# A change to a kernel

A Trainium2 kernel in raw Bass. Each change is traced through the code before it is run; then its result is given, and at the end why.

## The inputs

From the reference program:

~~~python
D_MODEL = 1024
BATCH = 1
SEQ = 1024
DEPTH = 1
DEC_BATCH = 8
DEC_SEQ = 1
PAST_LEN = 4096
PAGE_SIZE = 128
MIX_WIDTH = 2 * D_MODEL
GROUP_WIDTH = MIX_WIDTH // 4
POOL_WINDOWS = (2, 4, 8, 16)
POOL_GC = GROUP_WIDTH // len(POOL_WINDOWS)
POOL_BUF = max(POOL_WINDOWS) - 1
ML_HEADS = 4
ML_DK = GROUP_WIDTH // ML_HEADS
ML_DV = GROUP_WIDTH // ML_HEADS
ML_CHUNK = 128
SB_HEADS = 8
SB_DIM = GROUP_WIDTH // SB_HEADS
SB_BLOCK = 128
N_MEM = 256
MEM_HEADS = 4
MEM_DIM = GROUP_WIDTH // MEM_HEADS
EPS = 1e-6
IN_SPLITS = (GROUP_WIDTH, GROUP_WIDTH,
             GROUP_WIDTH, GROUP_WIDTH, GROUP_WIDTH, ML_HEADS, ML_HEADS, GROUP_WIDTH, GROUP_WIDTH,
             GROUP_WIDTH, GROUP_WIDTH, GROUP_WIDTH, GROUP_WIDTH,
             GROUP_WIDTH, GROUP_WIDTH)
IN_COLS = sum(IN_SPLITS)
SPLIT_POINTS = tuple(int(s) for s in np.cumsum(IN_SPLITS)[:-1])
kernel_name = "hymba_pool_mlstm_stickbreak_memxattn_step"
~~~

The reference program's inputs, by name, type and shape:

~~~text
x_prompt: float32 [1, 1024, 1024]
x_sample: float32 [8, 1, 1024]
mem_prompt: float32 [1, 256, 1024]
state_pool_buf: float32 [1, 8, 15, 512]
state_mlstm_C: float32 [1, 8, 4, 128, 128]
state_mlstm_n: float32 [1, 8, 4, 128]
state_mlstm_m: float32 [1, 8, 4]
cache_sb_k: float32 [1, 320, 128, 8, 64]
cache_sb_v: float32 [1, 320, 128, 8, 64]
cache_mem_k: float32 [1, 8, 256, 4, 128]
cache_mem_v: float32 [1, 8, 256, 4, 128]
page_table: int32 [8, 32]
norm_pre: float32 [1, 1024]
norm_post: float32 [1, 1024]
w_in: float32 [1, 1024, 6664]
pool_w: float32 [1, 4, 128, 128]
pool_scale: float32 [1, 512]
mlstm_gate_bias: float32 [1, 2, 4]
mlstm_norm: float32 [1, 512]
sb_logit_bias: float32 [1, 8]
mem_norm: float32 [1, 1024]
w_mem_kv: float32 [1, 1024, 1024]
w_out: float32 [1, 2048, 1024]
~~~

## The kernel

This version passes the check below. Parts that the changes do not touch are left out, as marked.

~~~python
from contextlib import ExitStack, contextmanager
import concourse.bass as bass
from concourse import mybir
ALU = mybir.AluOpType
ACT = mybir.ActivationFunctionType
AXX = mybir.AxisListType.X
F32 = mybir.dt.float32
F32R = mybir.dt.float32r
I32 = mybir.dt.int32
P = 128
DM = 1024
KT = DM // P
T = 1024
NB = 8
# ... lines 15 to 17 left out
GT = GW // P
TB = T // P
# ... lines 20 to 39 left out
def stage(nc):
    before = nc.snapshot_sems()
    with ExitStack() as ctx:
        yield ctx
    nc.clear_and_free_semaphores(nc.allocated_since(before))
    nc.all_engine_barrier()
class Signal:
    def __init__(self, ctx, nc, name, per, unit=1):
        self.sem = nc.alloc_semaphore(name)
        self.per, self.unit = per, unit
    def credit(self, engine):
        engine.sem_inc(self.sem, self.per * self.unit)
    def at(self, i, n):
        passes = i + 1 if self.unit == 1 else i
        return passes * (self.per * self.unit) + n * self.unit
# ... lines 55 to 63 left out
    def __init__(self, ctx, nc, tag, tiles, slots, xh, xl, banks, width=CH, chunks=3):
        sb = lambda name, dt: ctx.enter_context(nc.sbuf_tensor(f"{tag}_{name}", [P, slots, KT, P], dt))
        self.nc, self.tiles, self.slots, self.xh, self.xl, self.banks = nc, tiles, slots, xh, xl, banks
        self.chunks, self.width = chunks, width
        self.raw, self.hi, self.lo = sb("w_raw", F32), sb("w_hi", F32R), sb("w_lo", F32R)
        uses = [len(range(s, tiles, slots)) for s in range(slots)]
        self.landed = [Signal(ctx, nc, f"{tag}_w_landed{s}", uses[s], 16) for s in range(slots)]
        self.hi_ready = Signal(ctx, nc, f"{tag}_w_hi_ready", tiles)
        self.lo_ready = Signal(ctx, nc, f"{tag}_w_lo_ready", tiles)
        self.projected = Signal(ctx, nc, f"{tag}_projected", self.chunks * tiles)
        self.taken = Signal(ctx, nc, f"{tag}_taken", self.chunks * tiles)
# ... lines 75 to 78 left out
        earlier = [t for t in range(j) if t % self.slots == s] or \
                  [t - self.tiles for t in range(self.tiles) if t % self.slots == s]
        return j - earlier[-1]
    def load(self, sp, i, j, columns):
        prev = j - self.reach(j)
        sp.wait_ge(self.hi_ready.sem, self.hi_ready.at(i, prev + 1))
        sp.wait_ge(self.lo_ready.sem, self.lo_ready.at(i, prev + 1))
        sp.dma_start(self.raw[:, j % self.slots, :, :], columns).then_inc(self.landed[j % self.slots].sem, 16)
# ... lines 87 to 112 left out
    def take(self, act, i, j, out, func, scale=1.0):
# ... lines 114 to 118 left out
    def __init__(self, ctx, nc, tag, memory, gates, xh, xl, banks, memory_banks, width=CH, chunks=3):
        sb = lambda name, slots, dt: ctx.enter_context(nc.sbuf_tensor(f"{tag}_{name}", [P, slots, KT, P], dt))
        self.nc, self.memory, self.gates, self.width, self.chunks = nc, memory, gates, width, chunks
        self.xh, self.xl, self.banks, self.memory_banks = xh, xl, banks, memory_banks
        self.raw, self.hi, self.lo = sb("w_raw", 1, F32), sb("w_hi", 2, F32R), sb("w_lo", 2, F32R)
        sem = lambda name: nc.alloc_semaphore(f"{tag}_{name}")
        self.landed, self.hi_ready, self.lo_ready = sem("w_landed"), sem("w_hi_ready"), sem("w_lo_ready")
        self.memory_landed = (sem("m_landed0"), sem("m_landed1"))
        self.projected, self.loading = sem("projected"), sem("w_loading")
        self.taken, self.gated = sem("taken"), sem("gated")
# ... lines 129 to 135 left out
        before = sum(g < j for g in self.gates)
# ... lines 137 to 140 left out
    def load(self, sp, j, columns):
        first = 2 if j < self.memory else self.memory + 1
        if j >= first:
            earlier = j - 1 if j < self.memory else j
            sp.wait_ge(self.hi_ready, earlier)
            sp.wait_ge(self.lo_ready, earlier)
        sp.sem_inc(self.loading, 1)
        if j < self.memory:
            sp.dma_start(self.memory_raw[:, j % 2], columns).then_inc(self.memory_landed[j % 2], 16)
        else:
            sp.dma_start(self.raw[:, 0], columns).then_inc(self.landed, 16)
# ... lines 152 to 166 left out
        hi, lo = self.hi[:, j % 2], self.lo[:, j % 2]
# ... lines 168 to 185 left out
    def take(self, act, j, c, out, func, scale=1.0):
        act.wait_ge(self.projected, self.made(j) + c + 1)
        self.nc.scalar.activation(out, self.bank(j, c), func, scale=scale).then_inc(self.taken, 1)
class Shared:
    def __init__(self, ctx, nc, k):
        sb = lambda name, shape: ctx.enter_context(nc.sbuf_tensor("c_" + name, shape, F32))
        self.tiles = [(name, h) for h in range(MLH) for name in ("MK", "MV")]
        self.memory = len(self.tiles)
        self.tiles += [("V", 0), ("K", 0), ("Q", 0)]
        for i in range(GT - 1):
            self.tiles += [("K", i + 1), ("G", i), ("Q", i + 1), ("V", i + 1)]
        self.tiles += [("G", GT - 1)]
        self.tile_of = {t: j for j, t in enumerate(self.tiles)}
        self.kT, self.qT, self.vT = sb("kT", [P, 2, NT]), sb("qT", [P, 2, NT]), sb("vT", [P, NT])
        self.page_A = sb("page_A", [P, 1, NPG, SBH])
        self.stream = TileStream(ctx, nc, "c", self.memory, [self.tile_of["G", i] for i in range(GT)], k.xh, k.xl,
                                 k.bank[0:2], k.bank[6:8])
        self.keys = PagedScores(ctx, nc, k, "cp", 0, GT, 4, k.bank[7], self.page_A)
        self.first_columns = {"K": C_K, "Q": C_Q, "V": C_V, "G": C_G}
# ... lines 205 to 214 left out
    sb = lambda name, shape, dt=F32: ctx.enter_context(nc.sbuf_tensor("n_" + name, shape, dt))
    sem = lambda name: nc.alloc_semaphore("n_" + name)
# ... lines 217 to 223 left out
    rows, normed = sb("rows", [P, R, DM]), sb("normed", [P, R, DM])
# ... lines 225 to 227 left out
    gain_in, rows_in = (sem("gain_in0"), sem("gain_in1")), [sem(f"rows_in{s}") for s in range(R)]
    sum_done, ln_done, rstd_done = sem("sum_done"), sem("ln_done"), sem("rstd_done")
    normed_done, turned, hi_done, lo_done = sem("normed_done"), sem("turned"), sem("hi_done"), sem("lo_done")
    w_query_in, x_new_ready, q_summed, q_scaled, q_out = (sem(n) for n in ("w_query_in", "x_new_ready", "q_summed", "q_scaled", "q_out"))
    m_turned, m_tok, m_out, sending = sem("m_turned"), sem("m_tok"), (sem("m_out0"), sem("m_out1")), sem("m_sending")
# ... lines 233 to 281 left out
            def statistics(r):
                n, s = row_tiles[r][1], r % R
                act.wait_ge(rows_in[s], 16 * (r // R + 1))
                if r >= R:
                    act.wait_ge(turned, 2 * (r - R) + 2)
                nc.scalar.activation(normed[0:n, s, :], rows[0:n, s, :], ACT.Square,
                                     accum_out=stat[0:n, 0, r:r + 1]).then_inc(sum_done, 1)
                act.wait_ge(sum_done, r + 1)
                nc.scalar.activation(stat[0:n, 1, r:r + 1], stat[0:n, 0, r:r + 1], ACT.Ln,
                                     scale=1.0 / DM, bias=k.eps[0:n, :]).then_inc(ln_done, 1)
                act.wait_ge(ln_done, r + 1)
                nc.scalar.activation(stat[0:n, 2, r:r + 1], stat[0:n, 1, r:r + 1], ACT.Exp,
                                     scale=-0.5).then_inc(rstd_done, 1)
# ... lines 295 to 439 left out
def stick_breaking_prompt(nc, ctx, k, c_shared):
    sb = lambda name, shape, dt=F32: ctx.enter_context(nc.sbuf_tensor("c_" + name, shape, dt))
    sem = lambda name: nc.alloc_semaphore("c_" + name)
# ... lines 443 to 445 left out
    bias = keys.bias
    k_tok, v_tok = sb("k_tok", [P, TB, P]), sb("v_tok", [P, TB, P])
    mix = sb("mix", [P, NT])
# ... lines 449 to 461 left out
    piece = lambda g: (g // NU,) + pieces[g % NU]
# ... lines 463 to 473 left out
    gate_open, gated = sem("gate_open"), stream.gated
    y_taken, mix_out, new_kept = sem("y_taken"), (sem("mix_out0"), sem("mix_out1")), sem("new_kept")
    v_out, new_out, k_out, sending, storing = sem("v_out"), sem("new_out"), sem("k_out"), sem("sending"), sem("storing")
# ... lines 477 to 484 left out
    with nc.Block() as block:
# ... lines 486 to 537 left out
        def _(act):
# ... lines 539 to 561 left out
            def sigmoids(n):
# ... lines 563 to 571 left out
                nc.scalar.activation(A[:, n % RA, 0:w], Z[h][:, 0:w], ACT.Sigmoid,
                                     bias=bias[:, 2 * i + h:2 * i + h + 1]).then_inc(sig_ready, 1)
# ... lines 574 to 698 left out
        def _(pool):
            values.setup_pool(pool)
            def store(i, half):
                pool.wait_ge(y_taken, 2 * i + half + 1)
                pool.sem_inc(storing, 1)
                columns = slice(half * W, (half + 1) * W)
                pool.dma_start(k.mix_dram[i + 2 * GT, :, columns], mix[:, columns]).then_inc(mix_out[half], 16)
# ... lines 706 to 717 left out
        def _(pe):
# ... lines 719 to 747 left out
            def weigh(g):
# ... lines 749 to 756 left out
                for b in reversed(range(blocks)):
                    for h in range(2):
                        hs = slice(SBD * h, SBD * (h + 1))
                        last = nc.tensor.matmul(Y[hs, (q % KB) * P:(q % KB + 1) * P], v_tok[:, c * KB + b, hs],
                                                AT[:, (2 * g + h) % RT, b * P:(b + 1) * P],
                                                start=diagonal(q, c) and b == blocks - 1, stop=c == 0 and b == 0,
                                                skip_group_check=True)
# ... lines 764 to 803 left out
def constants(nc, ctx, k):
    sb = lambda name, shape, dt=F32: ctx.enter_context(nc.sbuf_tensor(name, shape, dt))
# ... lines 806 to 812 left out
    k.fold = sb("fold", [P, NB])
    k.eps = sb("eps", [P, 1])
    k.EPS_SET, k.IDENT_SET = 1, 3
    def fill(pool):
        filled = k.filled
        nc.gpsimd.memset(k.eps[:], EPS).then_inc(filled, 1)
# ... lines 819 to 822 left out
        for tile, value in ((k.from_here, 1.0), (k.ones, 1.0), (masked, 0.0),
                            (k.up_to, 0.0), (k.ones512, 1.0), (k.fold, 0.0)):
# ... lines 825 to 832 left out
        for g in range(4):
            nc.gpsimd.affine_select(out=k.fold[:], in_=k.fold[:], compare_op=ALU.not_equal, fill=1.0, base=-32 * g,
                                    pattern=[[-1, NB]], channel_multiplier=1).then_inc(filled, 1)
            pool.wait_ge(filled, 13 + g)
# ... lines 837 to 843 stand in the diff
    proj = Projection(ctx, nc, "d", 4, 2, k.xh, k.xl, k.bank[0:2])
    UNITS, UB = TB // 2, 2
    UT = UB * P
# ... lines 847 to 851 left out
    top, total, inv = sb("top", [P, 2, UB]), sb("total", [P, 2, UB]), sb("inv", [P, 2, UB])
# ... lines 853 to 867 left out
    scale_all, scale = sb("scale_all", [P, MLH]), sb("scale", [P, 1])
# ... lines 869 to 878 left out
    tables_set, scale_in, sending, bufs_moved = sem("tables_set"), sem("scale_in"), sem("sending"), sem("bufs_moved")
# ... lines 880 to 885 left out
    new_step, new_exp, new_back, new_taken = S("new_step", 4), S("new_exp", 1), S("new_back", 1), S("new_taken", 1)
    new_weighted, new_gated = S("new_weighted", 1), S("new_gated", 1)
# ... lines 888 to 892 left out
    with nc.Block() as block:
        @block.sync
        def _(sp):
# ... lines 896 to 909 left out
            for i in range(MLH):
                load_values(i, 0, 4)
                sp.wait_ge(new_weighted.sem, new_weighted.at(i, 0))
                sp.sem_inc(sending, 1)
                sp.dma_start(cache[:].rearrange("p b m d -> p (b m) d"),
                             k.cache_mem_k[:, :, bass.ds(i * P, P)]).then_inc(keys_in.sem, 16)
                sp.wait_ge(pool_done.sem, pool_done.at(i, 0))
                sp.sem_inc(sending, 1)
                sp.dma_start(pool_w[:], k.pool_w[:, bass.ds(i, 1), :].rearrange("p a d -> p (a d)")).then_inc(small_in.sem, 16)
                sp.dma_start(buf_rows[:], k.state_pool.rearrange("b r c -> (b r) c")[:, bass.ds(i * P, P)]).then_inc(small_in.sem, 16)
# ... lines 920 to 923 left out
                sp.sem_inc(sending, 1)
                sp.dma_start(cache[:].rearrange("p b m d -> p (b m) d"),
                             k.cache_mem_v[:, :, bass.ds(i * P, P)]).then_inc(values_in.sem, 16)
                load_values(i, 8, 10)
                load_tile(i + 1, 0)
# ... lines 929 to 934 stand in the diff
            n = 0
            for value, dst in [(1.0 / (t + 1), inv_count[:, :, t:t + 1]) for t in range(PAD)] + \
# ... lines 937 to 944 left out
            d_free.credit(pool)
            a_free.credit(pool)
            written.credit(pool)
            paged.setup_pool(pool)
            for i in range(MLH):
                pool.wait_ge(u_rows.sem, u_rows.at(i, 1))
                pool.sem_inc(sending, 1)
                pool.dma_start(k.pool_prompt[:, bass.ds(i * P, P)], out_rows[0:POOL_BUF, :]).then_inc(out_done.sem, 16)
                pool.dma_start(k.pool_sample[:, POOL_BUF - 1, bass.ds(i * P, P)], out_rows[POOL_BUF:NO, :]).then_inc(out_done.sem, 16)
                pool.wait_ge(out_done.sem, out_done.at(i, 2))
                pool.sem_inc(written.sem, 1)
# ... lines 956 to 961 left out
        def _(act):
# ... lines 963 to 965 left out
            for i in range(MLH):
                def exponent(n):
# ... lines 968 to 971 left out
                    for b in range(UB):
                        last = nc.scalar.activation(prob[:, s, b, :], pair(SC[s])[:, b, :], ACT.Exp,
                                                    bias=top[:, s, b:b + 1], accum_out=total[:, s, b:b + 1])
# ... lines 975 to 990 left out
                nc.scalar.activation(new_prob[:], B7[0:NB, 0:NMEM], ACT.Exp, bias=new_top[:],
                                     accum_out=new_total[:]).then_inc(new_exp.sem, 1)
# ... lines 993 to 1000 left out
        def _(dve):
# ... lines 1002 to 1008 left out
            for i in range(MLH):
# ... lines 1010 to 1028 left out
                def gated(half):
# ... lines 1030 to 1115 left out
                new_mix = lambda group: k.new_mix[:, bass.ds(i + group * GT, 1), :].rearrange("p a b -> p (a b)")
# ... lines 1117 to 1213 left out
def mlstm_gates(nc, ctx, k):
    sb = lambda name, shape, dt=F32: ctx.enter_context(nc.sbuf_tensor("g_" + name, shape, dt))
    sem = lambda name: nc.alloc_semaphore("g_" + name)
    proj = Projection(ctx, nc, "g", 1, 1, k.xh, k.xl, k.bank[0:3])
    G = 2 * MLH
    R = MLH * TB
# ... lines 1220 to 1231 left out
    new_out = sb("new_out", [NB, 3, MLH])
# ... lines 1233 to 1351 left out
    sb = lambda name, shape, dt=F32: ctx.enter_context(nc.sbuf_tensor("b_" + name, shape, dt))
    S = lambda name, per, unit=1: Signal(ctx, nc, "b_" + name, per, unit)
    sem = lambda name: nc.alloc_semaphore("b_" + name)
# ... lines 1355 to 1357 left out
    rows = sb("rows", [P, 3, T])
    new_rows = sb("new_rows", [P, 3, NB])
# ... lines 1360 to 1370 left out
    mix = sb("mix", [P, NT])
    den, h, sq = sb("den", [P, NT]), sb("h", [P, NT]), sb("sq", [P, NT])
    gain_all, gain = sb("gain_all", [P, MLH]), sb("gain", [P, 1])
# ... lines 1374 to 1380 left out
    small_in, sending, loading = sem("small_in"), sem("sending"), sem("loading")
# ... lines 1382 to 1393 left out
    h_ready, sq_ready, sq_summed, ln_done, rstd_ready = S("h_ready", 4), S("sq_ready", 1), S("sq_summed", 1), S("ln_done", 1), S("rstd_ready", 1)
    normed, mixed = S("normed", 1), S("mixed", 1)
# ... lines 1396 to 1704 left out
class PagedScores:
    PAIRS = NPG // 2
    def __init__(self, ctx, nc, k, tag, first, count, ring, sums, weights):
        sb = lambda name, shape, dt=F32: ctx.enter_context(nc.sbuf_tensor(f"{tag}_{name}", shape, dt))
        S = lambda name, per, unit=1: Signal(ctx, nc, f"{tag}_{name}", per, unit)
        self.nc, self.k, self.first, self.count, self.ring, self.SUMS = nc, k, first, count, ring, sums
        self.A = weights
        self.keys = sb("keys", [P, ring, 2, GW])
        self.page_ids, self.bias, self.q = sb("page_ids", [1, NB * NPG], I32), sb("page_bias", [P, SBH]), sb("q", [P, GW])
        self.z, self.soft, self.L = sb("page_z", [P, 2, SBH, NPG]), sb("page_soft", [P, SBH, NPG]), sb("page_L", [P, SBH, NPG])
        self.inclusive, self.total = self.soft, self.L
        self.loaded, self.sending = nc.alloc_semaphore(f"{tag}_page_loaded"), nc.alloc_semaphore(f"{tag}_page_sending")
# ... lines 1717 to 1719 left out
        self.scaled, self.z_ready, self.biased = S("scaled", NP), S("z_ready", NP), S("biased", 1)
        self.abs_done, self.exp_done, self.ln_done = S("page_abs", 1), S("page_exp", 1), S("page_ln", 1)
# ... lines 1722 to 1807 left out
class PagedValues:
    PAIRS = NPG // 2
    def __init__(self, ctx, nc, k, tag, first, count, ring, partial, weights):
        sb = lambda name, shape, dt=F32: ctx.enter_context(nc.sbuf_tensor(f"{tag}_{name}", shape, dt))
        S = lambda name, per, unit=1: Signal(ctx, nc, f"{tag}_{name}", per, unit)
        self.nc, self.k, self.first, self.count, self.ring, self.PARTIAL, self.A = nc, k, first, count, ring, partial, weights
        self.values, self.y_rows, self.own = sb("values", [P, ring, 2, GW]), sb("y_rows", [P, GW]), sb("own", [P, GW])
        sem = lambda name: nc.alloc_semaphore(f"{tag}_{name}")
        self.tables, self.cleared, self.spread = sem("own_tables"), sem("page_cleared"), sem("own_spread")
        self.sending = sem("values_sending")
        NP = self.PAIRS
        self.V_in = [S(f"values_in{s}", 2 * NP // ring, 16) for s in range(ring)]
        self.weighed, self.rows_taken = S("weighed", NP), S("rows_taken", 1)
        self.gather_done, self.kept = S("gather_done", 1), S("y_kept", 1)
# ... lines 1822 to 1837 left out
    def setup_vector(self, dve):
# ... lines 1839 to 1841 left out
        self.nc.vector.memset(self.PARTIAL[:, :], 0.0).then_inc(self.cleared, 1)
    def setup_tensor(self, pe):
        for s in (self.weighed, self.gather_done):
            s.credit(pe)
        pe.wait_ge(self.cleared, 2)
    def load_values(self, queue, i, r, page_ids):
# ... lines 1848 to 1851 left out
        queue.sem_inc(self.sending, 1)
        for e in range(2):
            queue.dma_start(self.values[:, s, e, :], self.k.cache_v[bass.ds(pages[e] * PAGE, PAGE), :]).then_inc(self.V_in[s].sem, 16)
    def weigh(self, pe, i, r):
# ... lines 1856 to 1860 left out
        for t in (r, r + 1):
            for e in range(2):
                p = 2 * t + e
                g = 32 * (p % 4)
                last = self.nc.tensor.matmul(self.PARTIAL[g:g + SBH, :], self.A[:, i % self.A.shape[1], p, :],
                                             self.values[:, t % self.ring, e, :], start=(p < 4), stop=(p >= NPG - 4),
                                             skip_group_check=True)
# ... lines 1868 to 1878 left out
                                         start=True, stop=True)
        last.then_inc(self.gather_done.sem, 1)
    def keep(self, dve, i):
# ... lines 1882 to 1993 stand in the diff
                    act.wait_ge(new_act, 1)
                nc.scalar.activation(new_tmp[:], FOLDED[h][0:NB, :], ACT.Square, accum_out=new_sq[:, h:h + 1]).then_inc(new_act, 1)
            act.wait_ge(new_step, 3)
# ... lines 1997 to 2113 stand in the diff
        ("n_prompt", (1, 1, MLH, DK)), ("n_sample", (1, NB, MLH, DK)),
        ("m_prompt", (1, 1, MLH)), ("m_sample", (1, NB, MLH)),
        ("k_prompt", (1, 1, T, SBH, SBD)), ("k_sample", (1, NB, 1, SBH, SBD)),
        ("v_prompt", (1, 1, T, SBH, SBD)), ("v_sample", (1, NB, 1, SBH, SBD)),
        ("mem_k", (1, 1, NMEM, MLH, DK)), ("mem_v", (1, 1, NMEM, MLH, DK)))
class Operands:
    def __init__(self, nc, ins, outs):
# ... lines 2121 to 2124 left out
        self.x_by_block = ins["x_prompt"].rearrange("a (r p) d -> p (a r) d", p=P)
        self.x_sample = ins["x_sample"].rearrange("b t d -> (b t) d")
        self.w_in, self.w_mem, self.w_out = (ins[n].rearrange("o (k p) c -> p (o k) c", p=P)
                                             for n in ("w_in", "w_mem_kv", "w_out"))
# ... lines 2129 to 2142 left out
        self.mix_dram = scratch("mix", [4 * GT, P, T])
        self.cache_mem_k, self.cache_mem_v = (ins[n].rearrange("o b (m p) h d -> p (o b m) (h d)", p=P)
                                              for n in ("cache_mem_k", "cache_mem_v"))
        self.y_by_block = outs["y_prompt"].rearrange("a (r p) d -> p (a r) d", p=P)
        self.y_sample = outs["y_sample"].rearrange("b t d -> (b t) d")
# ... lines 2148 to 2158 left out
def build(nc, ins, outs):
    k = Operands(nc, ins, outs)
    with ExitStack() as ctx:
        sb = lambda name, shape, dt=F32: ctx.enter_context(nc.sbuf_tensor(name, shape, dt))
        k.bank = [ctx.enter_context(nc.psum_tensor(f"bank{n}", [P, 512], F32)) for n in range(8)]
        constants(nc, ctx, k)
        k.new_mix = sb("new_mix", [P, 4 * GT, NB])
        k.y_new = sb("y_new", [P, GT, NB])
        normed = ctx.enter_context(ExitStack())
        k.mem_kT = normed.enter_context(nc.sbuf_tensor("mem_kT", [P, MLH, NMEM], F32))
        k.mem_v_tok = normed.enter_context(nc.sbuf_tensor("mem_v_tok", [P, MLH, NMEM // P, P], F32))
        k.xh, k.xl = (normed.enter_context(nc.sbuf_tensor(name, [P, KT, NT], F32R)) for name in ("xh", "xl"))
        with stage(nc) as both:
            shared = Shared(both, nc, k)
            with stage(nc) as inner:
                k.filled = nc.alloc_semaphore("constants_filled")
                first_stage(nc, inner, k, shared)
            with stage(nc) as inner:
                stick_breaking_prompt(nc, inner, k, shared)
        k.page_A = normed.enter_context(nc.sbuf_tensor("page_A", [P, NB - GT, NPG, SBH], F32))
        with ExitStack() as gates:
            k.a_col = gates.enter_context(nc.sbuf_tensor("a_col", [P, MLH * TB], F32))
            k.n_old = gates.enter_context(nc.sbuf_tensor("n_old", [P, MLH, NB], F32))
            with stage(nc) as inner:
# ... lines 2183 to 2193 stand in the diff
    from concourse.bass_utils import run_bass_kernel_spmd
    nc = bacc.Bacc("TRN2", target_bir_lowering=False, num_devices=1)
    arrays = {name: np.ascontiguousarray(a) for name, a in inputs.items()}
    ins = {name: nc.dram_tensor(name, a.shape, mybir.dt.from_np(a.dtype), kind="ExternalInput").ap()
           for name, a in arrays.items()}
    outs = {name: nc.dram_tensor("out_" + name, shape, F32, kind="ExternalOutput").ap() for name, shape in OUTS}
# ... lines 2200 to 2202 left out
~~~

## The check

Each version is built for the chip and then run in the instruction-level simulator with its race detector on. The run must end, and the outputs must be finite and agree with the reference within bounds. A version can fail by a data race, a semaphore race, a deadlock, NaN or inf, wrong values, a read of memory that it has not written, or a refusal by the build. The simulator fills memory that was never written with NaN and refuses most reads of bytes that still belong to an earlier tile.

## Change 1, to the kernel above

~~~diff
--- before.py
+++ after.py
@@ -837,7 +837,7 @@
         nc.gpsimd.tensor_copy(k.ident_r[:], k.ident[:]).then_inc(filled, 1)
         nc.gpsimd.tensor_copy(k.masked_r[:], masked[:]).then_inc(filled, 1)
     k.fill = fill
-def memory_and_pooling(nc, ctx, k):
+def memory_and_pooling(nc, ctx, k, output_start):
     sb = lambda name, shape, dt=F32: ctx.enter_context(nc.sbuf_tensor("d_" + name, shape, dt))
     S = lambda name, per, unit=1: Signal(ctx, nc, "d_" + name, per, unit)
     sem = lambda name: nc.alloc_semaphore("d_" + name)
@@ -929,6 +929,7 @@
                 load_values(i, 10, 12)
                 load_tile(i + 1, 1)
                 load_values(i, 12, paged.PAIRS)
+            output_start.load(sp)
             sp.wait_ge(bufs_moved, 16)
         @block.gpsimd
         def _(pool):
@@ -1882,112 +1883,155 @@
         dve.wait_ge(self.gather_done.sem, self.gather_done.at(i, 1))
         self.nc.vector.tensor_copy(self.k.y_new[:, :, i + self.first],
                                    self.PARTIAL[:, 0:GT]).then_inc(self.kept.sem, 1)
-def output(nc, ctx, k):
+class OutputStart:
+    WC = 2
+    ORDER = (4, 5, 2, 3, 6, 0, 7, 1)
+    def __init__(self, ctx, nc, k):
+        sb = lambda name, shape: ctx.enter_context(nc.sbuf_tensor("o_" + name, shape, F32, side="right"))
+        sem = lambda name: nc.alloc_semaphore("o_" + name)
+        self.k = k
+        self.raw, self.mix = sb("raw", [P, 2, self.WC, DM]), sb("mix", [P, 4 * GT, P])
+        self.w_in, self.early_in, self.late_in, self.mix_in = (sem("w_in0"), sem("w_in1")), sem("early_in"), sem("late_in"), sem("mix_in")
+    def load_weights(self, sp, c):
+        first = self.WC * self.ORDER[c]
+        sp.dma_start(self.raw[:, c % 2], self.k.w_out[:, first:first + self.WC, :]).then_inc(self.w_in[c % 2], 16)
+    def load_mix(self, sp, b, first, end, landed):
+        sp.dma_start(self.mix[:, first:end, :],
+                     self.k.mix_dram[first:end, :, b * P:(b + 1) * P].rearrange("k p t -> p k t")).then_inc(landed, 16)
+    def load(self, sp):
+        self.load_weights(sp, 0)
+        self.load_mix(sp, 0, GT, 3 * GT, self.early_in)
+        self.load_weights(sp, 1)
+def output(nc, ctx, k, begun):
     sb = lambda name, shape, dt=F32: ctx.enter_context(nc.sbuf_tensor("o_" + name, shape, dt))
-    S = lambda name, per, unit=1: Signal(ctx, nc, "o_" + name, per, unit)
     sem = lambda name: nc.alloc_semaphore("o_" + name)
     H = DM // 2
     KO = 4 * GT
-    WC = 2
+    WC, ORDER = begun.WC, begun.ORDER
     NW = KO // WC
+    LAG = 2
+    raw, mix, w_in, mix_in = begun.raw, begun.mix, begun.w_in, begun.mix_in
     w_hi, w_lo = sb("w_hi", [P, KO, DM], F32R), sb("w_lo", [P, KO, DM], F32R)
-    raw = sb("raw", [P, 2, WC, DM])
-    x = raw[:, 0]
-    mix = sb("mix", [P, KO, P])
+    x = [raw[:, s // 2, s % 2, :] for s in range(4)]
+    XN = 3
+    new_x = x[XN][0:NB, :]
     hi, lo = sb("mix_hi", [P, 2, KO, P], F32R), sb("mix_lo", [P, 2, KO, P], F32R)
-    gain, tmp, junk = sb("gain", [P, DM]), sb("tmp", [P, H]), sb("junk", [P, H])
-    new_rows = tmp
-    sq, ln, rstd = sb("sq", [P, 2, 2]), sb("ln", [P, 2]), sb("rstd", [P, 2])
-    both = sb("both", [P, 2])
-    new_sq, new_stat = sb("new_sq", [NB, 2]), sb("new_stat", [NB, 3])
-    new_x, new_tmp = sb("new_x", [NB, DM]), sb("new_tmp", [NB, H])
-    gain_in, cleared, new_x_in, new_out, sending = sem("gain_in"), sem("cleared"), sem("new_x_in"), sem("new_out"), sem("sending")
-    w_in, w_hi_ready, w_lo_ready, new_added = [sem("w_in0"), sem("w_in1")], sem("w_hi_ready"), sem("w_lo_ready"), sem("new_added")
-    mix_in = S("mix_in", 2, 16)
-    hi_ready, lo_ready, done = S("hi_ready", 2), S("lo_ready", 2), S("done", 2)
-    squared, sums_ready, ln_done, rstd_done = S("squared", 4), S("sums_ready", 2), S("ln_done", 2), S("rstd_done", 2)
-    scaled, added = S("scaled", 4), S("added", 4)
-    x_in, y_out = [S(f"x_in{b}", 1, 16) for b in range(2)], [S(f"y_out{b}", 1, 16) for b in range(2)]
-    new_step, new_folded, new_act = sem("new_step"), sem("new_folded"), sem("new_act")
-    ACC = [k.bank[2 * b:2 * b + 2] for b in range(2)]
+    gain, scaled_rows, junk = sb("gain", [P, DM]), sb("scaled", [P, DM]), sb("junk", [P, H])
+    new_rows = scaled_rows
+    sq, total, ln, rstd = sb("sq", [P, TB, 2]), sb("total", [P, TB]), sb("ln", [P, TB]), sb("rstd", [P, TB])
+    new_sq, new_stat, new_tmp = sb("new_sq", [NB, 2]), sb("new_stat", [NB, 3]), sb("new_tmp", [NB, H])
+    gain_in, cleared, new_gated, new_x_in, new_out, sending = (sem(n) for n in ("gain_in", "cleared", "new_gated", "new_x_in",
+                                                                               "new_out", "sending"))
+    w_hi_ready, w_lo_ready, new_added = sem("w_hi_ready"), sem("w_lo_ready"), sem("new_added")
+    hi_ready, lo_ready, done = sem("hi_ready"), sem("lo_ready"), sem("done")
+    squared, sums_ready, ln_done, rstd_done = sem("squared"), sem("sums_ready"), sem("ln_done"), sem("rstd_done")
+    scaled, added = sem("scaled"), sem("added")
+    x_in, y_out = [sem(f"x_in{s}") for s in range(4)], [sem(f"y_out{s}") for s in range(4)]
+    new_copied, new_folded, new_step, new_act = (sem(n) for n in ("new_copied", "new_folded", "new_step",
+                                                                           "new_act"))
+    ACC = [k.bank[2 * b:2 * b + 2] for b in range(3)]
     NEW, FOLDED = k.bank[4:6], k.bank[6:8]
+    EARLY, LATE = slice(GT, 3 * GT), (slice(3 * GT, KO), slice(0, GT))
+    parts = lambda b: b + 3 if b else 1
+    half = lambda h: slice(h * H, (h + 1) * H)
     with nc.Block() as block:
         @block.sync
         def _(sp):
-            sp.dma_start(mix[:], k.mix_dram[:, :, 0:P].rearrange("k p t -> p k t")).then_inc(mix_in.sem, 16)
-            for n in range(NW):
-                if n >= 2:
-                    sp.wait_ge(w_hi_ready, n - 1)
-                    sp.wait_ge(w_lo_ready, n - 1)
-                    sp.wait_ge(new_added, n - 1)
-                sp.dma_start(raw[:, n % 2], k.w_out[:, WC * n:WC * n + WC, :]).then_inc(w_in[n % 2], 16)
-                if n == NW - 2:
-                    sp.wait_ge(hi_ready.sem, hi_ready.at(0, 2))
-                    sp.wait_ge(lo_ready.sem, lo_ready.at(0, 2))
-                    sp.dma_start(mix[:], k.mix_dram[:, :, 2 * P:3 * P].rearrange("k p t -> p k t")).then_inc(mix_in.sem, 16)
-                if n == 0:
-                    sp.wait_ge(hi_ready.sem, hi_ready.at(0, 1))
-                    sp.wait_ge(lo_ready.sem, lo_ready.at(0, 1))
-                    sp.dma_start(mix[:], k.mix_dram[:, :, P:2 * P].rearrange("k p t -> p k t")).then_inc(mix_in.sem, 16)
+            def load_mix(b):
+                sp.wait_ge(hi_ready, parts(b - 1) + (2 if b == 1 else 0))
+                sp.wait_ge(lo_ready, parts(b - 1) + (2 if b == 1 else 0))
+                sp.sem_inc(sending, 1)
+                begun.load_mix(sp, b, 0, KO, mix_in)
+            def load_x(b):
+                if b >= 4:
+                    sp.wait_ge(y_out[b % 4], 32 * (b // 4))
+                if b == XN:
+                    sp.wait_ge(new_out, 16)
+                sp.sem_inc(sending, 1)
+                sp.dma_start(x[b % 4], k.x_by_block[:, b, :]).then_inc(x_in[b % 4], 16)
+            def store(b):
+                for h in range(2):
+                    sp.wait_ge(added, 2 * b + h + 1)
+                    sp.sem_inc(sending, 1)
+                    sp.dma_start(k.y_by_block[:, b, half(h)], x[b % 4][:, half(h)]).then_inc(y_out[b % 4], 16)
+            begun.load_mix(sp, 0, 3 * GT, KO, begun.late_in)
+            begun.load_mix(sp, 0, 0, GT, begun.late_in)
+            for c in range(2, NW):
+                sp.wait_ge(w_hi_ready, c - 1)
+                sp.wait_ge(w_lo_ready, c - 1)
+                sp.wait_ge(new_added, c - 1)
+                begun.load_weights(sp, c)
+                if c == 2:
                     sp.dma_start(gain[:], k.norm_post.to_broadcast([P, DM])).then_inc(gain_in, 16)
-                    sp.dma_start(new_x[:], k.x_sample).then_inc(new_x_in, 16)
+                if c == 3:
+                    load_mix(1)
+            sp.wait_ge(w_hi_ready, NW - 1)
+            sp.wait_ge(w_lo_ready, NW - 1)
+            sp.wait_ge(new_added, NW - 1)
+            load_x(0)
+            load_x(1)
+            load_mix(2)
             sp.wait_ge(w_hi_ready, NW)
             sp.wait_ge(w_lo_ready, NW)
             sp.wait_ge(new_added, NW)
-            def load_mix(n, i, b):
-                sp.wait_ge(hi_ready.sem, hi_ready.at(i, b + 1))
-                sp.wait_ge(lo_ready.sem, lo_ready.at(i, b + 1))
-                sp.sem_inc(sending, 1)
-                sp.dma_start(mix[:], k.mix_dram[:, :, bass.ds(n * P, P)].rearrange("k p t -> p k t")).then_inc(mix_in.sem, 16)
-            def exchange(i, more):
-                for b in range(2):
-                    sp.dma_start(x[:, b, :], k.x_by_block[:, bass.ds(i * 2 + b, 1), :].rearrange("p a d -> p (a d)")).then_inc(x_in[b].sem, 16)
-                for b in range(2):
-                    if b < more:
-                        load_mix(i * 2 + 3 + b, i + 1, b)
-                    sp.wait_ge(added.sem, added.at(i, 2 * b + 2))
-                    sp.sem_inc(sending, 1)
-                    sp.dma_start(k.y_by_block[:, bass.ds(i * 2 + b, 1), :].rearrange("p a d -> p (a d)"), x[:, b, :]).then_inc(y_out[b].sem, 16)
-                for b in range(2):
-                    sp.wait_ge(y_out[b].sem, y_out[b].at(i, 1))
-                    sp.sem_inc(sending, 1)
-            with sp.Fori(0, TB // 2 - 2) as i:
-                exchange(i, 2)
-            exchange(TB // 2 - 2, 1)
-            exchange(TB // 2 - 1, 0)
+            load_x(2)
+            sp.dma_start(new_x, k.x_sample).then_inc(new_x_in, 16)
+            load_mix(3)
+            store(0)
+            store(1)
+            load_mix(4)
+            load_x(4)
+            load_x(5)
             sp.wait_ge(new_step, 7)
-            sp.dma_start(k.y_sample, new_x[:]).then_inc(new_out, 16)
-            sp.wait_ge(new_out, 16)
+            sp.dma_start(k.y_sample, new_x).then_inc(new_out, 16)
+            load_x(XN)
+            for b in range(2, TB):
+                store(b)
+                if b + 3 < TB:
+                    load_mix(b + 3)
+                if b + 4 < TB:
+                    load_x(b + 4)
+            for s in range(4):
+                sp.wait_ge(y_out[s], 64)
         @block.scalar
         def _(act):
-            for s in (hi_ready, squared, ln_done, rstd_done):
-                s.credit(act)
+            def split_weights(c):
+                kk = slice(WC * ORDER[c], WC * ORDER[c] + WC)
+                act.wait_ge(w_in[c % 2], 16 * (c // 2 + 1))
+                nc.scalar.activation(w_hi[:, kk, :], raw[:, c % 2], ACT.Copy).then_inc(w_hi_ready, 1)
+            def split_mix(b):
+                act.wait_ge(mix_in, 16 * b)
+                if b >= 2:
+                    act.wait_ge(done, 2 * (b - 1))
+                nc.scalar.activation(hi[:, b % 2], mix[:], ACT.Copy).then_inc(hi_ready, 1)
+            def statistics(b):
+                for h in range(2):
+                    act.wait_ge(done, 2 * b + h + 1)
+                    act.wait_ge(squared, 2 * b + h)
+                    nc.scalar.activation(junk[:], ACC[b % 3][h][:, :], ACT.Square,
+                                         accum_out=sq[:, b, h:h + 1]).then_inc(squared, 1)
+                act.wait_ge(sums_ready, b + 1)
+                nc.scalar.activation(ln[:, b:b + 1], total[:, b:b + 1], ACT.Ln, scale=1.0 / DM,
+                                     bias=k.eps[:]).then_inc(ln_done, 1)
+                act.wait_ge(ln_done, b + 1)
+                nc.scalar.activation(rstd[:, b:b + 1], ln[:, b:b + 1], ACT.Exp, scale=-0.5).then_inc(rstd_done, 1)
             load_tables(nc, act, LN_EXP)
-            def split_mix(i, b):
-                act.wait_ge(mix_in.sem, mix_in.at(i, b + 1))
-                act.wait_ge(done.sem, done.at(i, b - 1))
-                nc.scalar.activation(hi[:, b], mix[:], ACT.Copy).then_inc(hi_ready.sem, 1)
-            def statistics(i, b):
-                act.wait_ge(done.sem, done.at(i, b + 1))
-                act.wait_ge(sums_ready.sem, sums_ready.at(i, b - 1))
-                for h in range(2):
-                    act.wait_ge(squared.sem, squared.at(i, 2 * b + h))
-                    nc.scalar.activation(junk[:], ACC[b][h][:, :], ACT.Square,
-                                         accum_out=sq[:, b, h:h + 1]).then_inc(squared.sem, 1)
-                act.wait_ge(sums_ready.sem, sums_ready.at(i, b + 1))
-                act.wait_ge(rstd_done.sem, rstd_done.at(i, b - 1))
-                nc.scalar.activation(ln[:, b:b + 1], both[:, b:b + 1], ACT.Ln, scale=1.0 / DM,
-                                     bias=k.eps[:]).then_inc(ln_done.sem, 1)
-                act.wait_ge(ln_done.sem, ln_done.at(i, b + 1))
-                act.wait_ge(added.sem, added.at(i, 2 * b - 2))
-                nc.scalar.activation(rstd[:, b:b + 1], ln[:, b:b + 1], ACT.Exp, scale=-0.5).then_inc(rstd_done.sem, 1)
-            split_mix(0, 0)
-            for n in range(NW):
-                act.wait_ge(w_in[n % 2], 16 * (n // 2 + 1))
-                nc.scalar.activation(w_hi[:, WC * n:WC * n + WC, :], raw[:, n % 2], ACT.Copy).then_inc(w_hi_ready, 1)
-                if n == 0:
-                    split_mix(0, 1)
-            split_mix(1, 0)
+            act.wait_ge(begun.early_in, 16)
+            nc.scalar.activation(hi[:, 0, EARLY, :], mix[:, EARLY, :], ACT.Copy).then_inc(hi_ready, 1)
+            split_weights(0)
+            split_weights(1)
+            act.wait_ge(begun.late_in, 32)
+            for part in LATE:
+                nc.scalar.activation(hi[:, 0, part, :], mix[:, part, :], ACT.Copy).then_inc(hi_ready, 1)
+            split_weights(2)
+            split_weights(3)
+            split_mix(1)
+            for c in range(4, NW):
+                split_weights(c)
+            split_mix(2)
+            statistics(0)
+            split_mix(3)
+            statistics(1)
             for h in range(2):
                 act.wait_ge(new_folded, h + 1)
                 if h:
@@ -1997,117 +2041,138 @@
             nc.scalar.activation(new_stat[:, 1:2], new_stat[:, 0:1], ACT.Ln, scale=1.0 / DM, bias=k.eps[0:NB, :]).then_inc(new_act, 1)
             act.wait_ge(new_act, 3)
             nc.scalar.activation(new_stat[:, 2:3], new_stat[:, 1:2], ACT.Exp, scale=-0.5).then_inc(new_act, 1)
-            statistics(0, 0)
-            split_mix(1, 1)
-            statistics(0, 1)
-            with act.Fori(1, TB // 2 - 1) as i:
-                for b in range(2):
-                    split_mix(i + 1, b)
-                    statistics(i, b)
-            for b in range(2):
-                statistics(TB // 2 - 1, b)
+            for b in range(2, TB):
+                if b + 2 < TB:
+                    split_mix(b + 2)
+                statistics(b)
         @block.vector
         def _(dve):
-            for s in (lo_ready, sums_ready, scaled, added):
-                s.credit(dve)
+            def split_weights(c):
+                kk = slice(WC * ORDER[c], WC * ORDER[c] + WC)
+                dve.wait_ge(w_hi_ready, c + 1)
+                nc.vector.tensor_tensor(w_lo[:, kk, :], raw[:, c % 2], w_hi[:, kk, :].bitcast(F32),
+                                        ALU.subtract).then_inc(w_lo_ready, 1)
+            def split_part(part, count):
+                dve.wait_ge(hi_ready, count)
+                nc.vector.tensor_tensor(lo[:, 0, part, :], mix[:, part, :], hi[:, 0, part, :].bitcast(F32),
+                                        ALU.subtract).then_inc(lo_ready, 1)
+            def split_mix(b):
+                dve.wait_ge(hi_ready, parts(b))
+                nc.vector.tensor_tensor(lo[:, b % 2], mix[:], hi[:, b % 2].bitcast(F32), ALU.subtract).then_inc(lo_ready, 1)
+            def scale_rows(b):
+                dve.wait_ge(added, 2 * b)
+                for h in range(2):
+                    dve.wait_ge(done, 2 * b + h + 1)
+                    nc.vector.tensor_tensor(scaled_rows[:, half(h)], ACC[b % 3][h][:, :], gain[:, half(h)],
+                                            ALU.mult).then_inc(scaled, 1)
+            def add_rows(b):
+                dve.wait_ge(squared, 2 * b + 2)
+                nc.vector.tensor_tensor(total[:, b:b + 1], sq[:, b, 0:1], sq[:, b, 1:2], ALU.add).then_inc(sums_ready, 1)
+                dve.wait_ge(rstd_done, b + 1)
+                dve.wait_ge(x_in[b % 4], 16 * (b // 4 + 1))
+                for h in range(2):
+                    dve.wait_ge(scaled, 2 * b + h + 1)
+                    rows = x[b % 4][:, half(h)]
+                    nc.vector.scalar_tensor_tensor(out=rows, in0=scaled_rows[:, half(h)], scalar=rstd[:, b:b + 1], in1=rows,
+                                                   op0=ALU.mult, op1=ALU.add).then_inc(added, 1)
+            gated = k.new_mix[:, 2 * GT:3 * GT, :]
+            nc.vector.tensor_tensor(gated, gated, k.y_new[:], ALU.mult).then_inc(new_gated, 1)
             for h in range(2):
                 nc.vector.memset(NEW[h][:, :], 0.0).then_inc(cleared, 1)
-            gated = k.new_mix[:, 2 * GT:3 * GT, :]
-            nc.vector.tensor_tensor(gated, gated, k.y_new[:], ALU.mult).then_inc(cleared, 1)
-            def split_mix(i, b):
-                dve.wait_ge(hi_ready.sem, hi_ready.at(i, b + 1))
-                nc.vector.tensor_tensor(lo[:, b], mix[:], hi[:, b].bitcast(F32), ALU.subtract).then_inc(lo_ready.sem, 1)
-            def normed_rows(i, b):
-                dve.wait_ge(squared.sem, squared.at(i, 2 * b + 2))
-                dve.wait_ge(ln_done.sem, ln_done.at(i, b - 1))
-                nc.vector.tensor_tensor(both[:, b:b + 1], sq[:, b, 0:1], sq[:, b, 1:2], ALU.add).then_inc(sums_ready.sem, 1)
-                dve.wait_ge(rstd_done.sem, rstd_done.at(i, b + 1))
-                dve.wait_ge(x_in[b].sem, x_in[b].at(i, 1))
-                for h in range(2):
-                    cs = slice(h * H, (h + 1) * H)
-                    dve.wait_ge(added.sem, added.at(i, 2 * b + h))
-                    nc.vector.scalar_tensor_tensor(out=tmp[:], in0=ACC[b][h][:, :], scalar=rstd[:, b:b + 1],
-                                                   in1=gain[:, cs], op0=ALU.mult, op1=ALU.mult).then_inc(scaled.sem, 1)
-                    dve.wait_ge(scaled.sem, scaled.at(i, 2 * b + h + 1))
-                    nc.vector.tensor_tensor(x[:, b, cs], x[:, b, cs], tmp[:], ALU.add).then_inc(added.sem, 1)
-            split_mix(0, 0)
-            for n in range(NW):
-                dve.wait_ge(w_hi_ready, n + 1)
-                nc.vector.tensor_tensor(w_lo[:, WC * n:WC * n + WC, :], raw[:, n % 2], w_hi[:, WC * n:WC * n + WC, :].bitcast(F32),
-                                        ALU.subtract).then_inc(w_lo_ready, 1)
-                if n == 0:
-                    split_mix(0, 1)
+            split_part(EARLY, 1)
+            split_weights(0)
+            split_weights(1)
+            for n, part in enumerate(LATE):
+                split_part(part, 2 + n)
+            split_weights(2)
+            split_weights(3)
+            split_mix(1)
+            for c in range(4, NW):
+                split_weights(c)
             dve.wait_ge(new_added, NW)
             for h in range(2):
-                if h:
-                    dve.wait_ge(new_folded, 1)
-                nc.vector.tensor_copy(new_rows[:], NEW[h][:, :]).then_inc(new_step, 1)
-            split_mix(1, 0)
+                nc.vector.tensor_copy(new_rows[:, half(h)], NEW[h][:, :]).then_inc(new_copied, 1)
+            split_mix(2)
+            dve.wait_ge(gain_in, 16)
+            dve.wait_ge(new_folded, 2)
+            scale_rows(0)
+            add_rows(0)
+            split_mix(3)
+            scale_rows(1)
+            add_rows(1)
+            nc.vector.memset(new_stat[:], 0.0).then_inc(new_step, 2)
+            dve.wait_ge(new_step, 2)
             dve.wait_ge(new_act, 2)
             nc.vector.tensor_tensor(new_stat[:, 0:1], new_sq[:, 0:1], new_sq[:, 1:2], ALU.add).then_inc(new_step, 1)
             dve.wait_ge(new_act, 4)
             dve.wait_ge(new_x_in, 16)
-            dve.wait_ge(gain_in, 16)
             for h in range(2):
-                cs = slice(h * H, (h + 1) * H)
                 dve.wait_ge(new_step, 3 + 2 * h)
                 nc.vector.scalar_tensor_tensor(out=new_tmp[:], in0=FOLDED[h][0:NB, :], scalar=new_stat[:, 2:3],
-                                               in1=gain[0:NB, cs], op0=ALU.mult, op1=ALU.mult).then_inc(new_step, 1)
+                                               in1=gain[0:NB, half(h)], op0=ALU.mult, op1=ALU.mult).then_inc(new_step, 1)
                 dve.wait_ge(new_step, 4 + 2 * h)
-                nc.vector.tensor_tensor(new_x[:, cs], new_x[:, cs], new_tmp[:], ALU.add).then_inc(new_step, 1)
-            normed_rows(0, 0)
-            split_mix(1, 1)
-            normed_rows(0, 1)
-            with dve.Fori(1, TB // 2 - 1) as i:
-                for b in range(2):
-                    split_mix(i + 1, b)
-                    normed_rows(i, b)
-            for b in range(2):
-                normed_rows(TB // 2 - 1, b)
+                nc.vector.tensor_tensor(new_x[:, half(h)], new_x[:, half(h)], new_tmp[:], ALU.add).then_inc(new_step, 1)
+            for b in range(2, TB):
+                if b + 2 < TB:
+                    split_mix(b + 2)
+                scale_rows(b)
+                add_rows(b)
         @block.tensor
         def _(pe):
-            done.credit(pe)
-            def products(b, kk):
-                for h in range(2):
-                    for n, (m, w) in enumerate(((hi, w_hi), (hi, w_lo), (lo, w_hi))):
-                        last = nc.tensor.matmul(ACC[b][h][:, :], m[:, b, kk, :], w[:, kk, h * H:(h + 1) * H],
-                                                start=(kk == 0 and n == 0), stop=(kk == KO - 1 and n == 2))
-                return last
-            pe.wait_ge(cleared, 3)
-            pe.wait_ge(hi_ready.sem, hi_ready.at(0, 1))
-            pe.wait_ge(lo_ready.sem, lo_ready.at(0, 1))
+            def product(b, kk, h, first, final):
+                for n, (m, w) in enumerate(((hi, w_hi), (hi, w_lo), (lo, w_hi))):
+                    last = nc.tensor.matmul(ACC[b % 3][h][:, :], m[:, b % 2, kk, :], w[:, kk, half(h)],
+                                            start=first and n == 0, stop=final and n == 2)
+                if final:
+                    last.then_inc(done, 1)
+            def piece(b, c):
+                for e in range(WC):
+                    for h in range(2):
+                        product(b, WC * ORDER[c] + e, h, c == 0 and e == 0, c == NW - 1 and e == WC - 1)
+            def new_piece(c):
+                for e in range(WC):
+                    kk, g = WC * ORDER[c] + e, 32 * ((2 * e + c) % 4)
+                    for h in range(2):
+                        last = nc.tensor.matmul(NEW[h][g:g + NB, :], k.new_mix[:, kk, :], raw[:, c % 2, e, half(h)],
+                                                start=(c < 2), stop=(c >= NW - 2), skip_group_check=True)
+                last.then_inc(new_added, 1)
+            def mix_ready(b):
+                pe.wait_ge(hi_ready, parts(b))
+                pe.wait_ge(lo_ready, parts(b))
+            pe.wait_ge(cleared, 2)
+            pe.wait_ge(new_gated, 1)
             for c in range(NW):
                 pe.wait_ge(w_in[c % 2], 16 * (c // 2 + 1))
-                for e in range(WC):
-                    kk = WC * c + e
-                    for h in range(2):
-                        g = 32 * ((2 * e + c) % 4)
-                        last = nc.tensor.matmul(NEW[h][g:g + NB, :], k.new_mix[:, kk, :], raw[:, c % 2, e, h * H:(h + 1) * H],
-                                                start=(c < 2), stop=(c >= NW - 2), skip_group_check=True)
-                last.then_inc(new_added, 1)
+                new_piece(c)
                 pe.wait_ge(w_hi_ready, c + 1)
                 pe.wait_ge(w_lo_ready, c + 1)
-                if c == 1:
-                    pe.wait_ge(hi_ready.sem, hi_ready.at(0, 2))
-                    pe.wait_ge(lo_ready.sem, lo_ready.at(0, 2))
-                for b in range(2):
-                    if b == 1 and c == 0:
-                        continue
-                    for kk in range(0 if b == 1 and c == 1 else WC * c, WC * c + WC):
-                        last = products(b, kk)
-                    if c == NW - 1:
-                        last.then_inc(done.sem, 1)
+                if c == 0:
+                    mix_ready(0)
+                if c == 4:
+                    pe.wait_ge(hi_ready, 3)
+                    pe.wait_ge(lo_ready, 3)
+                piece(0, c)
+                if c == LAG:
+                    mix_ready(1)
+                if c >= LAG:
+                    piece(1, c - LAG)
+            for c in range(NW - LAG, NW):
+                piece(1, c)
             for h in range(2):
-                pe.wait_ge(new_step, h + 1)
-                nc.tensor.matmul(FOLDED[h][0:NB, :], k.fold[:], new_rows[:], start=True, stop=True).then_inc(new_folded, 1)
-            with pe.Fori(1, TB // 2) as i:
-                for b in range(2):
-                    pe.wait_ge(added.sem, added.at(i, 2 * b - 2))
-                    pe.wait_ge(hi_ready.sem, hi_ready.at(i, b + 1))
-                    pe.wait_ge(lo_ready.sem, lo_ready.at(i, b + 1))
-                    for kk in range(KO):
-                        last = products(b, kk)
-                    last.then_inc(done.sem, 1)
+                pe.wait_ge(new_copied, h + 1)
+                nc.tensor.matmul(FOLDED[h][0:NB, :], k.fold[:], new_rows[:, half(h)], start=True, stop=True).then_inc(new_folded, 1)
+            for b in range(2, TB):
+                mix_ready(b)
+                if b >= 3:
+                    pe.wait_ge(scaled, 2 * (b - 3) + 2)
+                    pe.wait_ge(squared, 2 * (b - 3) + 2)
+                if b < TB - 1:
+                    for c in range(NW):
+                        piece(b, c)
+                else:
+                    for h in range(2):
+                        for kk in range(KO):
+                            product(b, kk, h, kk == 0, kk == KO - 1)
 OUTS = (("y_prompt", (1, T, DM)), ("y_sample", (NB, 1, DM)),
         ("pool_prompt", (1, 1, POOL_BUF, GW)), ("pool_sample", (1, NB, POOL_BUF, GW)),
         ("C_prompt", (1, 1, MLH, DK, DK)), ("C_sample", (1, NB, MLH, DK, DK)),
@@ -2183,11 +2248,13 @@
                 mlstm_gates(nc, inner, k)
             with stage(nc) as inner:
                 mlstm(nc, inner, k)
-        with stage(nc) as inner:
-            memory_and_pooling(nc, inner, k)
-        normed.close()
-        with stage(nc) as inner:
-            output(nc, inner, k)
+        with stage(nc) as last:
+            begun = OutputStart(last, nc, k)
+            with stage(nc) as inner:
+                memory_and_pooling(nc, inner, k, begun)
+            normed.close()
+            with stage(nc) as inner:
+                output(nc, inner, k, begun)
 def kernel(**inputs):
     import numpy as np
     import concourse.bacc as bacc
~~~

### Trace

1. The diff, hunk by hunk.
 - `memory_and_pooling` takes `output_start`. After its loop, sync calls `output_start.load(sp)`, before the wait on `bufs_moved`.
 - `OutputStart` holds `raw` and `mix` on the right side of SBUF and five semaphores.
 - `output` uses weight order (4,5,2,3,6,0,7,1), four x slots aliased onto `raw`, three ACC bank pairs 0-5, NEW on 4-5 and FOLDED on 6-7.
 - Sync: new loads, stores and waits.
 - Scalar: split mix parts, and `statistics` per block.
 - Vector: `scale_rows` apart from `add_rows`, and a memset of `new_stat`.
 - Tensor: pieces with a lag of 2, then blocks 2 to 7.
 - `build`: an outer stage around both stages.

2. Early loads. `load` issues weights 0 into `raw[:,0]`, mix rows 4..11 into `mix`, and weights 1 into `raw[:,1]`. The stick-breaking stage stores row `i + 2 * GT`, so rows 8..11 are its own and a stage barrier follows it. The stores of rows 4..7 and of the memory stage's rows are left out. The late loads of rows 12..15 and 0..3 are issued in the output stage, behind a barrier. The split fits the group order; nothing printed contradicts it.

3. Lifetime. Can the inner stage exit clear `w_in` or free `raw` during flight? The inner `stage` snapshots after `OutputStart` has allocated, so `allocated_since(before)` omits those five. The buffers belong to `last`, and they are on the other side from the tensors that `normed.close()` frees. This closes.

4. Space. The old output held w 128 KiB, raw 16, mix 8, hi/lo 32, gain 4, tmp 2, junk 2, new_x 4, new_tmp 2: 198 KiB. The new one holds 128+16+8+32+4+4+2+2 = 196 KiB. The statistics arrays grow by some 170 bytes. Output shrinks. The memory stage gains 24 KiB; its total cannot be formed from the printed lines.

5. Weight ring. Sync loads c after `w_hi_ready`, `w_lo_ready` and `new_added` reach c-1. For c=2 that is 1 and for c=7 it is 6, so the previous holder of each slot is fully read. `w_in[c % 2]` then has one load in flight, and its waits are 16, 32, 48, 64. `load_x(0)` and `load_x(1)` follow counts of 7 (chunk 6 consumed). `load_x(2)` and `new_x` follow 8. Correct.

6. Mix counts. `hi_ready` becomes 1 for EARLY, 2 and 3 for LATE, 4 for block 1, 5 for block 2 and 10 for block 7, matching `parts`. PE chunks 0..3 read kk 8,9,10,11,4,5,6,7, all EARLY. From c=4 it waits for 3 on both signals, then reads 12,13,0,1,14,15,2,3. `load_mix(1)` waits 1+2=3; `load_mix(2)` waits 4. Only one `mix_in` load is in flight.

7. Does PE at c=2 deadlock in `mix_ready(1)`? It needs scalar past `split_weights(3)`, whose load needs counts of 2, reached in c=1. `load_mix(1)` follows that load and needs counts of 3, given by the LATE splits. Vector then gives `lo_ready` 4 after `w_hi_ready` 4. No cycle.

8. hi/lo reuse. Scalar's `split_mix(2)` waits for `done` 2, the end of block 0; block 4 waits for 6, the end of block 2; block 7 waits for 12. Vector follows through `hi_ready`. The `done` order is block 0 at c=7, then block 1 after the trailing pieces, giving 3 and 4. The Trainium skill's TensorE page states that matmuls complete in program order, so these increments cover earlier operand reads.

9. PSUM writers. NEW is zeroed in banks 4,5. c=0 starts quadrants 0 and 64, c=1 starts 32 and 96. c=6 and 7 stop all four. ACC[2] is also banks 4,5, but PE waits for `new_copied` 1 and 2 before FOLDED and reaches block 2 afterwards. Block 3 reuses ACC[0] after `scaled` 2 and `squared` 2; block 7 reuses ACC[1] after both reach 10. Writes against reads are ordered.

10. PSUM readers. `statistics(b)` waits for `done`, and scalar reads `ACC[b % 3][h]`. `scale_rows(b)` also waits only for `done` (and `added` for its buffer) and reads the same bank. Is one ordered after the other? For b=2,h=0 scalar passes on `done` 5 and vector on `done` 5; neither waits for the other. The old vector read followed `rstd_done` and so both squares. The PSUM page of the Trainium skill says that two engines reading one bank and quadrant at once collide on the chip. Both accesses are reads of unchanging bytes, so there is no conflicting write. Whether the simulator's detector counts read against read is not shown by the printed lines. This place remains open.

11. `scaled_rows`. `new_rows` aliases it; `scale_rows(0)` waits for `new_folded` 2, after both fold reads. Later blocks wait for `added` 2b. `add_rows` waits for each `scaled` count, `rstd_done` and `x_in`. `junk` is guarded by `squared`.

12. x slots. Block 4 reloads x[0] after `y_out[0]` reaches 32, two stores of 16. Block 3 waits for `new_out`, so the sample rows have left x[3]. Block 7 waits for 32 after `store(3)`. Final counts are 64 per slot.

13. Sample rows. The memset adds 2 to `new_step`, the sum makes 3, and the half-steps make 4,5,6,7. The retained scalar `new_step` wait for 3 precedes Ln; `new_act` 4 precedes use. Sync gets past `store(1)` because x(0), x(1) and mix(3) are already issued, so vector reaches the sample work. `new_stat` is ordered after the memset.

14. Tail. `split_mix(b + 2)` stops after b=5. Sync's b=2 stores, loads mix 5 and x 6; b=3 loads mix 6 and x 7; b=4 loads mix 7. Block 7 finishes h=0 in bank 2 first, and scalar may then read it while PE writes bank 3. Different banks, no clash.

15. Weighing. Counts, aliases and ring reuses close. The riskiest new access is vector's read in `scale_rows` beside scalar's square of the same bank. Its write side is closed by `pe.wait_ge(scaled, ...)` and `pe.wait_ge(squared, ...)`, while read against read stays a chip hazard that the check may or may not report. A pass is the likelier forecast, with a bank conflict as the main alternative.

Verdict before the run: it passes the check (chance of passing: 60 in 100).

### Result

The version failed with a data race.

~~~text
PsumBankConflict: PSUM bank conflict (core 0): DVE READ(bank0) and the earlier Activation READ(bank0) both use PSUM bank 0, partitions 0-31, and nothing orders them: the earlier instruction is Activation instruction #747 and engine DVE is only synchronized with Activation instructions through #746.
Prior Instruction I-21333 : ACT Activation wait:S[o_squared]>=0 out=[dt.float32@o_junk_set:[[512, 128], [1, 512]], dt.float32@o_sq_set:[[16, 128], [1, 1]]] in=[dt.float32@bank0_set:[[512, 128], [1, 512]], 0, 1, 0] func=ActivationFunctionType.Square  update:S[o_squared]++1
Current Instruction I-21473 : DVE TensorTensor wait:S[o_done]>=1 out=[dt.float32@o_scaled_set:[[1024, 128], [1, 512]]] in=[dt.float32@bank0_set:[[512, 128], [1, 512]], dt.float32@o_gain_set:[[1024, 128], [1, 512]]] op=AluOpType.mult  update:S[o_scaled]++1
~~~

## Trying a fix

Step 10 found this fault: for b=0, h=0, `scale_rows` reads bank0 after `o_done` 1, unordered with the `Square` Activation #747 (DVE knows only #746). Each vector read needs `squared` at 2b+h+1; that wait also implies `done`.

~~~diff
--- before.py
+++ after.py
@@ -2063,5 +2063,5 @@
                 dve.wait_ge(added, 2 * b)
                 for h in range(2):
-                    dve.wait_ge(done, 2 * b + h + 1)
+                    dve.wait_ge(squared, 2 * b + h + 1)
                     nc.vector.tensor_tensor(scaled_rows[:, half(h)], ACC[b % 3][h][:, :], gain[:, half(h)],
                                             ALU.mult).then_inc(scaled, 1)
~~~

The count 2b+h+1 is raised by the square of exactly that half, so both halves of all eight blocks are covered. Scalar issues both squares before it waits for `sums_ready`, so no cycle arises. No buffer or count changes. The PE already waits for both readers before reusing a pair. The main risk is a second fault that this one hid, in the early loads or the left-out lines. Chance of passing: 86 in 100.

The patched version passed the check.

The run confirms that the `squared` wait removes the reported conflict and that no second fault stood behind it in the check; the patched version was not run on a chip. The patch cures the fault. It gives up the overlap of Vector's multiply with Scalar's square on the same half, the very overlap that was unsafe. Both multiplies can still precede `rstd_done`, as the change intended. No other place needs mending in the printed lines.

## Why change 1 failed

Two engines that use one PSUM bank and quadrant must be ordered, even when both only read. The run's message gives this rule, and the Trainium skill's PSUM page says the same of the chip. In the passing kernel `dve.wait_ge(rstd_done.sem, rstd_done.at(i, b + 1))` stood before Vector's read of `ACC[b][h]`, after both squares.

The PSUM page reports that a ScalarE read beside a VectorE read raised `PSUM_COLLISION` and mostly returned wrong data. In the failing version the overlap is possible in any block.

The trace in hindsight. Step 10 found the pair and its missing order, and rightly cited the PSUM page that two reads collide on the chip. Its sentence "Both accesses are reads of unchanging bytes, so there is no conflicting write" is true but clears nothing, since the conflict needs no write. It left open only whether the check reports read against read. The waits on `squared` and `rstd_done` stood ahead of the PSUM read and now stand behind it in `add_rows`. Neither `done` nor `added` orders the read against the squares of its own block, and this showed the fault before the run.

The deciding error is the forecast in step 15. It named this read as the riskiest and rightly said that PE's waits close only its write side, but it still held a pass likelier although no order between the two readers had been found.

Step 4's figure of some 170 bytes is also off. `sq`, `total`, `ln` and `rstd` take 64+32+32+32 = 160 bytes per partition; before, `sq`, `both`, `ln` and `rstd` took 16+8+8+8 = 40. The growth is 120 bytes, which does not affect the verdict.

To carry over. When a change moves one engine's access to a PSUM bank or removes a wait before it, check that it is still ordered against every access, read or write, by another engine to the same bank and quadrant. A wait by both readers on the same matmul count does not order them against each other, and two reads can still collide.
